# A change to a kernel

A Trainium2 kernel in raw Bass. Each change is traced through the code before it is run; then its result is given, and at the end why.

## The inputs

From the reference program:

~~~python
D_MODEL = 1024
BATCH = 1
SEQ = 256
DEPTH = 2
DEC_BATCH = 1
DEC_SEQ = 32
PAST_LEN = 512
CHUNK = 64
PLE_DIM = 256
MLA_HEADS = 8
NOPE_DIM = 64
ROPE_DIM = 32
V_DIM = 64
Q_LORA = 384
KV_LORA = 256
ROPE_THETA = 10000.0
Q_BLOCK = 128
ATTN_SCALE = (NOPE_DIM + ROPE_DIM) ** -0.5
HG_HEADS = 4
HG_DK = 128
HG_DV = 128
HG_FDIM = HG_HEADS * HG_DK
HG_IDIM = HG_HEADS * HG_DV
HG_BLOCK = 16
N_GROUPS = 4
EXPERTS_PER_GROUP = 8
N_EXPERTS = N_GROUPS * EXPERTS_PER_GROUP
TOP_K = 2
D_EXPERT = 512
MOE_BLOCK = 128
DN_ALPHA = (2 * DEPTH) ** 0.25
DN_BETA = (8 * DEPTH) ** -0.25
EPS = 1e-6
SPLITS = (Q_LORA, KV_LORA, ROPE_DIM, HG_FDIM, HG_FDIM, HG_IDIM, HG_IDIM, D_MODEL, D_MODEL)
D_IN = Q_LORA + KV_LORA + ROPE_DIM + 2 * HG_FDIM + 2 * HG_IDIM + 2 * D_MODEL
kernel_name = 'hybrid_mla_hgrn2_hmoe_stream_step'
~~~

The reference program's inputs, by name, type and shape:

~~~text
x_prompt: float32 [1, 256, 1024]
x_sample: float32 [1, 32, 1024]
p_prompt: float32 [2, 1, 256, 256]
p_sample: float32 [2, 1, 32, 256]
cache_ckv: float32 [2, 1, 512, 256]
cache_krope: float32 [2, 1, 512, 32]
state_hgrn: float32 [2, 1, 4, 128, 128]
ln0_g: float32 [1024]
ln0_b: float32 [1024]
w_in: float32 [2, 1024, 4768]
q_norm: float32 [2, 384]
w_uq: float32 [2, 384, 768]
kv_norm: float32 [2, 256]
w_uk: float32 [2, 256, 8, 64]
w_uv: float32 [2, 256, 8, 64]
hg_lb: float32 [2, 512]
hg_norm: float32 [2, 512]
w_br_a: float32 [2, 512, 1024]
w_br_b: float32 [2, 512, 1024]
w_out: float32 [2, 1024, 1024]
ln1_g: float32 [2, 1024]
ln1_b: float32 [2, 1024]
w_router_group: float32 [2, 1024, 4]
w_router_expert: float32 [2, 1024, 32]
w_e_gate: float32 [2, 32, 1024, 512]
w_e_up: float32 [2, 32, 1024, 512]
w_e_down: float32 [2, 32, 512, 1024]
w_ple: float32 [2, 256, 1024]
w_ple_gate: float32 [2, 1024, 1024]
ln2_g: float32 [2, 1024]
ln2_b: float32 [2, 1024]
~~~

## The kernel

This version passes the check below. Parts that the changes do not touch are left out, as marked.

~~~python
import numpy as np
import concourse.bass as bass
from concourse import mybir
from contextlib import ExitStack
F32 = mybir.dt.float32
I32 = mybir.dt.int32
U32 = mybir.dt.uint32
ALU = mybir.AluOpType
ACT = mybir.ActivationFunctionType
AX = mybir.AxisListType
D = 1024
SEQ, DEC, PAST = 256, 32, 512
DEPTH = 2
# ... lines 14 to 18 left out
EXPERTS, GROUPS, PER_GROUP = 32, 4, 8
# ... lines 20 to 25 left out
P = 128
NT = [128, 128, 32]
T0 = [0, 128, 256]
T = 288
KEYS = PAST + DEC
LEVELS = 7
RING, SLOT = 8, 2048
# ... lines 33 to 35 left out
QUAD, QUADS, CAP = 4, EXPERTS // 4, 32
# ... lines 37 to 40 left out
def constants():
# ... lines 42 to 60 left out
    for i in range(3):
        pos = (np.arange(P) + (T0[i] if i < 2 else PAST)).astype(np.float32)
        ang = pos[:, None] * inv[None, :].astype(np.float32)
        cs, sn = np.cos(ang), np.sin(ang)
        c[:, C_ROPE + 64 * i:C_ROPE + 64 * (i + 1)] = np.concatenate([cs, cs, -sn, sn], 1)
    return c
def mask_rows():
    r = np.zeros((2, 2, SEQ), np.float32)
# ... lines 69 to 72 left out
def chunk_order(a):
    return np.ascontiguousarray(a.reshape(a.shape[:-1] + (P, 8)).swapaxes(-1, -2).reshape(a.shape))
# ... lines 75 to 100 left out
PIECES = weight_pieces()
MOE_PIECES = [(w, h, e) for w in ("eg", "eu", "ed") for h in range(2) for e in range(QUAD)]
LAYER_PIECES = len(PIECES) + QUADS * len(MOE_PIECES)
OFF = dict(cq=(0, 384), kv=(384, 672), f=(672, 1184), q=(1184, 1696), i=(1696, 2208), g=(2208, 2720),
# ... lines 105 to 123 left out
def gated_tensor_jobs():
    out = []
    main, side = 0, 0
    def enter(*jobs):
        nonlocal main
        for job in jobs:
            out.append((job, main % 6))
            main += 1
    def gates(place):
        nonlocal side
        for job in gates_done_at(place):
            out.append((job, 6 + side % 2))
# ... lines 136 to 155 left out
MIX_JOBS = [(("wo", 0, 2), 0), (("wo", 1, 2), 1), (("wo", 0, 0), 2), (("wo", 1, 0), 3), (("t1", 2, 0), 4), (("t1", 2, 1), 5),
            (("rt", 2), 7), (("t1", 0, 0), 0), (("t1", 0, 1), 1), (("wo", 0, 1), 6), (("rt", 0), 3),
            (("rk", 2), 4), (("rk", 0), 5), (("wo", 1, 1), 2), (("t1", 1, 0), 0), (("t1", 1, 1), 1), (("rt", 1), 3),
            (("pl", 0, 2), 2), (("pg", 0, 2), 5), (("rk", 1), 4), (("XT0", 0), 6), (("XT0", 1), 7), (("cnt",), 3)]
MIX_ORDER = [2, 0, 1]
# ... lines 161 to 167 stand in the diff
    tokens = [(("XT", 0), 2), (("XT", 1), 3)] if g < QUADS - 1 else []
    combine = [(job, b) for job, b in zip(COMBINE_JOBS, (7, 0, 1, 2, 3))]
    j = [(("G",), 0)] + plain(0, 1, 2, 3) + ([(("ST0",), 4)] if g == 0 else []) + [(("U",), 1)] + plain(1, 0, 7, 0)
# ... lines 171 to 176 stand in the diff
    if g < QUADS - 1:
        j += [(("ST",), 4)]
    return j
class Book:
    def __init__(self):
# ... lines 182 to 188 left out
        for layer in range(DEPTH):
# ... lines 190 to 193 left out
            for g in range(QUADS):
                for job, b in expert_jobs(g):
                    enter((layer,) + job if job[0] in ("pl", "pg", "ST0") else (layer, "moe", g) + job, b)
# ... lines 197 to 204 left out
        self.eng, self.sem, self.n = eng, sem, 0
    def step(self, ins):
        self.n += 1
        ins.then_inc(self.sem, 1)
        self.eng.wait_ge(self.sem, self.n)
# ... lines 210 to 226 left out
def expert_slots(dense):
# ... lines 228 to 234 left out
    for k in range(QUADS * len(MOE_PIECES)):
        half = first_g + k // QUAD
# ... lines 237 to 239 left out
        out.append(i)
        if i != LNW_SLOT:
            turns.append((half, i))
    return out
def first_released(n):
    layer, k = divmod(n, LAYER_PIECES)
    return len(PIECES) <= k < len(PIECES) + QUAD
def in_blocks(n):
    return BEFORE[n] is not None and first_released(BEFORE[n])
def place_pieces():
    slots, fills, before = [], [], []
    count, last = [0] * SLOTS, [None] * SLOTS
    dense = list(range(RING))
    for layer in range(DEPTH):
        order = [dense[k % RING] for k in range(len(PIECES))]
        order += expert_slots(dense)
        for i in order:
            slots.append(i)
            before.append(last[i])
            count[i] += 2 if last[i] is not None and first_released(last[i]) else 1
            fills.append(count[i])
# ... lines 261 to 263 left out
SLOT_OF, FILLS, BEFORE = place_pieces()
LNW_PIECES = [divmod(SLOT_OF[layer * LAYER_PIECES:].index(LNW_SLOT) - len(PIECES), len(MOE_PIECES)) for layer in range(DEPTH)]
assert all(g == 0 and MOE_PIECES[i][0] == "eu" for g, i in LNW_PIECES)
def spare_slots(layer):
    first = layer * LAYER_PIECES + len(PIECES)
    last = {SLOT_OF[first + k]: divmod(k, len(MOE_PIECES)) for k in range(QUADS * len(MOE_PIECES))}
    out = [i - RING for i, (g, k) in sorted(last.items())
           if RING <= i < RING + ARENA_SLOTS and g == QUADS - 1 and MOE_PIECES[k][0] != "ed"]
    assert len(out) > QUAD
    return out[0:QUAD + 1]
SPARE = [spare_slots(layer) for layer in range(DEPTH)]
# ... lines 275 to 277 left out
def build(nc, x_prompt, x_sample, p_prompt, p_sample, cache_ckv, cache_krope, state_hgrn,
# ... lines 279 to 284 left out
    with ctx:
        def sb(name, cols, dt=F32):
            return ctx.enter_context(nc.sbuf_tensor(name, [P, cols], dt))
        def sem(name):
            return ctx.enter_context(nc.semaphore(name))
# ... lines 290 to 294 left out
        def x_chunks(t, first=0, n=D):
# ... lines 296 to 305 left out
        sm = sb("small", 192)
# ... lines 307 to 309 left out
        def carve(start, *shape):
            n = int(np.prod(shape))
# ... lines 312 to 325 left out
        Y = 4320
        qT = carve(Y, HEADS, 256)
        qTs = carve(Y + 2048, HEADS, 32)
        ckv = carve(Y + 2304, 3, KVL)
        ckvT = carve(Y + 3072, 2, T)
        krp = carve(Y + 3648, 3, QK)
        kT = carve(Y + 3936, HEADS, 256)
        fw = carve(Y + 3936, 3, 512)
        val = carve(Y + 5984, 2, 512)
        qlatT = carve(Y + 5984, 2, 256)
        latT = carve(Y + 6496, 2, 256)
        Z = Y + 7008
# ... lines 338 to 360 left out
        mg = carve(H, 3, D)
# ... lines 362 to 370 left out
        acc = carve(0, 2, D)
        acc2 = carve(2 * D, 2 * P)
# ... lines 373 to 375 left out
        selT = carve(3648, T)
# ... lines 377 to 385 left out
        hidT = carve(6080, 4, 128)
        ye = [hid, eh]
        acc_s = carve(4544, D)
        arena_w = [carve(FIRST_SLOT + i * SLOT, SLOT) for i in range(ARENA_SLOTS)]
        extra_w = [[arena_w[i] for i in SPARE[layer][0:QUAD]] for layer in range(DEPTH)]
        more_homes = [arena_w[SPARE[layer][QUAD]] for layer in range(DEPTH)]
        more_hidT = [home[:, 0:512].rearrange("p (c t) -> p c t", c=4) for home in more_homes]
# ... lines 393 to 402 left out
        suf = cst[:, C_SUF:C_SUF + P]
        tri = cst[:, C_TRI:C_TRI + P]
        ones = cst[:, C_ONE:C_ONE + P]
        iota = cst[:, C_IOTA:C_IOTA + 32]
# ... lines 407 to 413 stand in the diff
        ssk = sm[:, 24:27]
        mx = sm[:, 32:48]
        nb = sm[:, 48:64]
        psum_ = sm[:, 64:80]
        prec = sm[:, 80:96]
        oss = sm[:, 96:108]
        mvs = sm[:, 108:114]
        bend = sm[:, 116:128]
# ... lines 422 to 428 stand in the diff
        consts_in = sem("consts_in")
        ident_in = sem("ident_in")
        ln0_in = sem("ln0_in")
        x_in = sem("x_in")
# ... lines 433 to 444 left out
        ln_var = sem("ln_var")
# ... lines 446 to 481 left out
        more_weights = sem("more_weights")
# ... lines 483 to 488 left out
        def job_done(eng, key):
            eng.wait_ge(matmuls_done, book.number(key))
        def job_read(eng, key):
            eng.wait_ge(bank_emptied[book.bank(key)], book.uses(key) + 1)
        def emptied(ins, key):
            return ins.then_inc(bank_emptied[book.bank(key)], 1)
        def bank(key):
            return banks[book.bank(key)]
        def further_passes(eng, layer, turn, body, each_pass=None):
            eng.wait_ge(counts_out, layer + 1)
            fullest = eng.value_load(counts[0:1, 0:1], min_val=0, max_val=T)
            with eng.If(fullest > CAP):
                with eng.Fori(1, MAX_PASS) as k:
                    if each_pass:
                        each_pass()
                    with eng.Fori(0, QUADS) as g:
# ... lines 505 to 518 left out
        def by_chunks(layer):
            return layer < DEPTH - 1
        def sums(layer, t, j):
            if t == 2:
                return acc2[:, P * j:P * j + P]
            return acc[:, t, 512 * j:512 * j + 512]
        def for_sums(layer, t, b):
            return b[:, 0:held(t)]
        def slot(n):
            i = SLOT_OF[n]
            if i < RING:
                return ring[:, i * SLOT:(i + 1) * SLOT]
            if i == LEVEL_SLOT:
                return cst[:, C_LEV:C_LEV + SLOT]
            if i == LB_SLOT:
                return lbr[:, :]
            if i == LNW_SLOT:
                return early
            return xTw[:, 0:SLOT] if i == XT_SLOT else arena_w[i - RING]
# ... lines 538 to 543 left out
        def _(sp):
            def wait_used(n):
                layer, k = divmod(n, LAYER_PIECES)
                if k < len(PIECES):
                    job_done(sp, (layer,) + last_use(PIECES[k]))
# ... lines 549 to 559 stand in the diff
                sp.dma_start(dst, src).then_inc(ring_full[SLOT_OF[n]], 16)
            def await_slot(n):
                layer, k = divmod(n, LAYER_PIECES)
                i = SLOT_OF[n]
                if i >= RING and (BEFORE[n] is None or BEFORE[n] < layer * LAYER_PIECES):
                    if i == LEVEL_SLOT:
                        job_read(sp, (layer, "A", 2, HH - 1, 0))
                    elif i == XT_SLOT:
                        job_done(sp, (layer, "pg", 1, 2))
                    elif i == LNW_SLOT:
                        sp.wait_ge(ln_out, 3 * (2 * layer + 1) + 3)
                    else:
                        job_done(sp, (layer, "mT", 2, 1))
                        sp.wait_ge(stored, 16 * 8 * (layer + 1))
                elif BEFORE[n] is not None:
                    wait_used(BEFORE[n])
            for t in range(3):
                src = x_prompt[0, T0[t]:T0[t] + P, :] if t < 2 else x_sample[0]
                sp.dma_start(x[0:NT[t], t, :], src).then_inc(x_in, 16)
            sp.dma_start(lnw[:, 0, :], ln0_g.partition_broadcast(P)).then_inc(ln0_in, 16)
            sp.dma_start(lnw[:, 1, :], ln0_b.partition_broadcast(P)).then_inc(ln0_in, 16)
            sp.dma_start(ident, consts[:, C_ID:C_ID + P]).then_inc(ident_in, 16)
            for layer in range(DEPTH):
# ... lines 583 to 589 stand in the diff
                    src = experts[w][g * QUAD + e:g * QUAD + e + 1, :, h, :].rearrange("e p n -> p e n")
                    load(layer * LAYER_PIECES + len(PIECES) + k, 1, SLOT, src)
                def load_blocks(ks):
                    for c in range(2):
# ... lines 594 to 607 stand in the diff
                            w, h, e = MOE_PIECES[i]
                            n = layer * LAYER_PIECES + len(PIECES) + k
# ... lines 610 to 616 stand in the diff
                    if key == ("pg", 1, 1):
                        for k in range(early_pieces):
                            load_expert(k)
                    name = key[0]
                    if layer and key == ("uq", 0):
                        wait_used(LEVELS_GONE)
                        sp.dma_start(cst_c[:, C_LEV:C_END], consts[:, C_LEV:C_END]).then_inc(consts_in, 16)
                    if n == RING // 2:
                        sp.dma_start(cst_c[:, C_ID + P:C_END], consts[:, C_ID + P:C_END]).then_inc(consts_in, 16)
# ... lines 626 to 628 left out
                    elif name in ("ga", "gb"):
                        a = OFF[name][0] + 512 * key[1]
                        load(n, 4, 512, win[:, 4 * key[2]:4 * key[2] + 4, a:a + 512])
                    elif name == "uq":
                        load(n, 3, 384, w_uq[layer].rearrange("(p c) n -> p c n", c=3)[:, :, 384 * key[1]:384 * key[1] + 384])
                    elif name in ("uk", "uv"):
                        w = w_uk if name == "uk" else w_uv
                        load(n, 2, 512, w[layer].rearrange("(p c) h n -> p c (h n)", c=2))
                    elif name in ("bra", "brb"):
                        w = w_br_a if name == "bra" else w_br_b
                        load(n, 4, 512, w[layer].rearrange("(c p) n -> p c n", p=P)[:, :, 512 * key[1]:512 * key[1] + 512])
                    elif name in ("wo", "pg"):
                        w = w_out if name == "wo" else w_ple_gate
                        v = w[layer].rearrange("(c p) n -> p c n" if name == "wo" else "(p c) n -> p c n", c=8)
                        load(n, 4, 512, v[:, 4 * key[2]:4 * key[2] + 4, 512 * key[1]:512 * key[1] + 512])
                    else:
# ... lines 645 to 656 stand in the diff
            pool.wait_ge(zeroed, 1)
            pool.memset(eps_col, EPS).then_inc(eps_set, 1)
            def load_ln(k, g_row, b_row):
                pool.wait_ge(ln_out, 3 * k)
                pool.dma_start(lnw[:, 0, :], g_row.partition_broadcast(P)).then_inc(lnw_in, 16)
                pool.dma_start(lnw[:, 1, :], b_row.partition_broadcast(P)).then_inc(lnw_in, 16)
            for layer in range(DEPTH):
# ... lines 664 to 675 left out
                for t in range(3):
                    job_read(pool, (layer, "kv", t))
                    dst = ckv_p[layer, 0, T0[t]:T0[t] + P, :] if t < 2 else ckv_s[layer, 0]
                    pool.dma_start(dst, ckv[0:NT[t], t, :]).then_inc(stored, 16)
                    pool.wait_ge(kr_out, 3 * layer + t + 1)
                    dst = krope_p[layer, 0, T0[t]:T0[t] + P, :] if t < 2 else krope_s[layer, 0]
# ... lines 682 to 702 left out
                job_done(pool, (layer, "moe", 0, "U"))
                load_ln(2 + 2 * layer, ln2_g[layer], ln2_b[layer])
                pool.wait_ge(stored, 16 * 8 * (layer + 1))
            for t in range(3):
                pool.wait_ge(ln_out, 3 * 2 * DEPTH + t + 1)
                dst = y_prompt[0, T0[t]:T0[t] + P, :] if t < 2 else y_sample[0]
                pool.dma_start(dst, x[0:NT[t], t, :]).then_inc(stored, 16)
            pool.wait_ge(stored, 16 * (8 * DEPTH + 3))
        @block.tensor
        def _(pe):
            def open_bank(key):
                if book.uses(key):
                    pe.wait_ge(bank_emptied[book.bank(key)], book.uses(key))
                return bank(key)
            def arrived(n):
                pe.wait_ge(ring_full[SLOT_OF[n]], 16 * FILLS[n])
            def done(ins, n=1):
                return ins.then_inc(matmuls_done, n)
            def mm(out, lhsT, rhs, first, last):
                return pe.matmul(out, lhsT, rhs, start=first, stop=last, skip_group_check=True)
            def project(layer, key, tiles, lhs, width, names, blocks=4, turned=None):
                ns = [piece_number(layer, nm) for nm in names]
                for n in ns:
                    arrived(n)
                for t in tiles:
                    b = open_bank((layer,) + key + (t,))
                    k = 0
                    for n in ns:
                        w = slot(n)[:, 0:blocks * width].rearrange("p (c n) -> p c n", c=blocks)
                        for c in range(blocks):
                            if turned and c == 0:
                                job_read(pe, (layer, turned, t, k // blocks))
                            first, last = k == 0, k == blocks * len(ns) - 1
                            tokens = lhs[:, k, T0[t]:T0[t] + NT[t]]
                            for cols, out in cuts(b, t, width):
                                ins = mm(out, tokens, w[:, c, cols], first, last)
                            k += 1
                    done(ins)
            def project_half(layer, key, t, lhs, names, h):
                n = piece_number(layer, names[h])
                arrived(n)
                b = open_bank((layer,) + key + (t,)) if h == 0 else bank((layer,) + key + (t,))
                w = slot(n).rearrange("p (c n) -> p c n", c=4)
                for c in range(4):
                    ins = mm(b[0:NT[t], :], lhs[:, 4 * h + c, T0[t]:T0[t] + NT[t]], w[:, c, :], h + c == 0, h + c == 4)
                if h == 1:
                    done(ins)
            def transposes(layer, key, parts, wait=None):
                b = open_bank((layer,) + key)
                for a, m, src in parts:
                    ins = pe.transpose(b[0:m, a:a + src.shape[0]], src, ident[0:src.shape[0], 0:src.shape[0]])
                done(ins)
# ... lines 755 to 759 left out
            for layer in range(DEPTH):
# ... lines 761 to 1017 left out
                def plain_low(j, t):
                    n = piece_number(layer, ("pl",))
                    arrived(n)
                    w = slot(n).rearrange("p (c n) -> p c n", c=2)
                    b = open_bank((layer, "pl", j, t))
                    for c in range(2):
                        for cols, out in cuts(b, t):
                            ins = mm(out, pT[:, c, T0[t]:T0[t] + NT[t]],
                                     w[:, c, 512 * j + cols.start:512 * j + cols.stop], c == 0, c == 1)
                    done(ins)
# ... lines 1028 to 1036 left out
                def rank(t):
                    pe.wait_ge(route_out, 3 * layer + MIX_ORDER.index(t) + 1)
                    b = open_bank((layer, "rk", t))
                    for k, s in enumerate(MIX_ORDER[0:MIX_ORDER.index(t)]):
                        mm(b[0:NT[t], 0:32], ones[0:NT[s], 0:NT[t]], route[0:NT[s], s, :], k == 0, False)
                    done(mm(b[0:NT[t], 0:32], tri[0:NT[t], 0:NT[t]], route[0:NT[t], t, :], t == MIX_ORDER[0], True))
                def gather_first(tiles):
                    for h in range(2):
                        key = (layer, "XT0", h)
                        b = open_bank(key) if tiles[0] == MIX_ORDER[0] else bank(key)
                        for t in tiles:
                            for c in range(4):
                                k = 4 * h + c
                                ins = mm(b[:, c * P:(c + 1) * P], x[0:NT[t], t, k * P:k * P + P], sel[0:NT[t], t, :],
                                         t == MIX_ORDER[0] and c == 0, t == MIX_ORDER[2])
                        if tiles[-1] == MIX_ORDER[2]:
                            done(ins)
# ... lines 1054 to 1071 left out
                pe.wait_ge(sel_out, QUADS * layer + 1)
                gather_first((1,))
                b = open_bank((layer, "cnt"))
                for t in range(3):
                    ins = mm(b[0:1, 0:32], ones[0:NT[t], 0:1], route[0:NT[t], t, :], t == 0, t == 2)
                done(ins)
                def combine_sample(b, choice=selT, rows=ye):
                    for j in range(2):
                        for e in range(4):
                            ins = mm(b[DEC * e:DEC * e + DEC, P * j:P * j + P], choice[:, T0[2]:T], rows[j][:, P * e:P * e + P], True, True)
                    return ins
                def gather(keys):
                    for h in range(2):
                        b = open_bank(keys[h])
                        for t in range(3):
                            for c in range(4):
                                k = 4 * h + c
                                ins = mm(b[:, c * P:(c + 1) * P], x[0:NT[t], t, k * P:k * P + P], sel[0:NT[t], t, :],
                                         t + c == 0, t == 2)
                        done(ins)
                def transpose_choice(key):
                    b = open_bank(key)
                    for t in range(3):
                        ins = pe.transpose(b[:, T0[t]:T0[t] + NT[t]], selw[0:NT[t], t, :], ident[0:NT[t], 0:NT[t]])
                    done(ins)
                def more(g, n):
                    phase = lambda ins: ins.then_inc(more_matmuls, 1)
                    pe.wait_ge(more_chosen, n + 1)
                    for h in range(2):
                        for c in range(4):
                            k = 4 * h + c
                            for t in range(3):
                                mm(banks[h][:, c * P:(c + 1) * P], x[0:NT[t], t, k * P:k * P + P], sel[0:NT[t], t, :], t == 0, t == 2)
                    for t in range(3):
                        ins = pe.transpose(banks[2][:, T0[t]:T0[t] + NT[t]], selw[0:NT[t], t, :], ident[0:NT[t], 0:NT[t]])
                    phase(ins)
                    pe.wait_ge(more_read, n * 5 + 1)
                    for m in range(2):
                        for h in range(2):
                            pe.wait_ge(more_weights, n * 384 + 64 * (2 * m + h + 1))
                            for c in range(4):
                                for e in range(QUAD):
                                    ins = mm(banks[3 + m][32 * e:32 * e + 32, :], xeT[:, 4 * h + c, 32 * e:32 * e + 32],
                                             extra_w[layer][e][:, c * 512:(c + 1) * 512], h + c == 0, h + c == 4)
                            phase(ins)
                    pe.wait_ge(more_read, n * 5 + 2)
                    for c in range(4):
# ... lines 1119 to 1131 stand in the diff
                        for j in range(2):
                            mm(banks[2 * t + j][:, :], more_selT[layer][:, T0[t]:T0[t] + P], (hid, more_eh[layer])[j], True, True)
                    phase(combine_sample(banks[4], more_selT[layer], (hid, more_eh[layer])))
                    pe.wait_ge(more_read, n * 5 + 5)
                first = layer * LAYER_PIECES + len(PIECES)
                for g in range(QUADS):
                    key = lambda *k: (layer, "moe", g) + k
                    tokens = [key("XT", h) for h in range(2)]
                    def first_layer(name, m):
                        b = open_bank(key(name))
                        for h in range(2):
                            if name == "G":
                                job_read(pe, (layer, "XT0", h) if g == 0 else (layer, "moe", g - 1, "XT", h))
                            ns = [first + len(MOE_PIECES) * g + 8 * m + 4 * h + e for e in range(QUAD)]
                            for n in ns:
                                arrived(n)
                            for c in range(4):
                                for e in range(QUAD):
                                    ins = mm(b[32 * e:32 * e + 32, :], xeT[:, 4 * h + c, 32 * e:32 * e + 32],
                                             slot(ns[e])[:, c * 512:(c + 1) * 512], h + c == 0, h + c == 4)
                                if name == "G" and g == 0 and h == 0 and c == 1:
                                    ins.then_inc(block_used, 1)
                            if h == 0:
                                ins.then_inc(halves_used, 1)
                        done(ins)
                    first_layer("G", 0)
                    if g == 0:
                        plain(0, 1)
                        pe.wait_ge(selw_out, QUADS * layer + 1)
                        transpose_choice((layer, "ST0"))
                    first_layer("U", 1)
                    if g == 0:
                        plain(1, 0)
                    elif g < QUADS - 1:
                        pe.wait_ge(sel_out, QUADS * layer + 2 + g)
                        gather(tokens)
                    job_read(pe, key("U"))
                    b = open_bank(key("hT"))
                    for c in range(4):
                        ins = pe.transpose(b[:, c * P:(c + 1) * P], hid[:, c:DE:4], ident)
                    done(ins)
                    job_read(pe, key("hT"))
                    if g == QUADS - 1:
                        for job in COMBINE_JOBS + [("Y", 0), ("Y", 1), ("XT", 0), ("XT", 1)]:
# ... lines 1176 to 1208 stand in the diff
                        gather(tokens)
                    if g < QUADS - 1:
                        pe.wait_ge(selw_out, QUADS * layer + 2 + g)
                        transpose_choice(key("ST"))
        @block.scalar
        def _(act):
# ... lines 1215 to 1219 left out
            def layer_norm(k, tiles=range(3)):
                for t in tiles:
                    act.wait_ge(ln_var, ln_place(k, t))
                    n = NT[t]
                    rstd(ln_rs[0:n, t:t + 1], mvs[0:n, 2 * t + 1:2 * t + 2], 1.0, n, ln_rstd)
            def read_x(key_name, layer, t, halves):
                for h in halves:
# ... lines 1227 to 1229 left out
                    emptied(act.copy(xT[:, 4 * h:4 * h + 4, T0[t]:T0[t] + NT[t]], src), key)
            def norm_and_turn(k, layer, behind_first=None):
                for t in range(3):
                    layer_norm(k, (t,))
                    if layer < DEPTH:
# ... lines 1235 to 1244 left out
            for layer in range(DEPTH):
# ... lines 1246 to 1291 left out
                def early_gate(name, j, t):
                    key, w = (layer, name, j, t), held(t)
                    job_done(act, key)
                    emptied(act.copy(dict(ga=gate_a, gb=gate_b)[name][j][t][:, 0:w], bank(key)[:, 0:w]), key)
# ... lines 1296 to 1300 left out
                for t in range(3):
# ... lines 1302 to 1304 left out
                    emptied(act.copy(ckvT[:, :, T0[t]:T0[t] + NT[t]], src), key)
# ... lines 1306 to 1378 left out
                emptied(act.copy(aT[:, :, T0[2]:T], bank(key)[:, 0:128].rearrange("p (c t) -> p c t", c=4)), key)
# ... lines 1380 to 1396 left out
                for t in range(3):
# ... lines 1398 to 1426 left out
                    emptied(act.copy(oT[:, :, T0[t]:T0[t] + n], bank(key)[:, :].rearrange("p (h t) -> p h t", h=HH)[:, :, 0:n]), key)
                for name, j, t in GATE_ORDER:
                    z = dict(ga=gate_a, gb=gate_b)[name][j][t][:, 0:held(t)]
# ... lines 1430 to 1441 left out
                for t in MIX_ORDER:
                    n = NT[t]
                    act.wait_ge(route_e, 3 * layer + MIX_ORDER.index(t) + 1)
# ... lines 1445 to 1448 left out
                def read_tokens(key):
                    job_done(act, key)
                    emptied(act.copy(xeT[:, 0:4, :], bank(key)[:, :].rearrange("p (c t) -> p c t", c=4)), key)
                def read_choice(key):
# ... lines 1453 to 1459 stand in the diff
                        for e in range(QUAD):
                            src = experts[r // 2][bass.ds(g * QUAD + e, 1), :, r % 2, :].rearrange("e p n -> p (e n)")
                            act.dma_start(extra_w[layer][e], src).then_inc(more_weights, 16)
                        if r == 2:
                            act.activation(more_eh[layer], banks[3][:, :], ACT.Silu).then_inc(more_gated, 1)
                for g in range(QUADS):
                    key = (layer, "moe", g, "G")
# ... lines 1467 to 1472 left out
                    elif g < QUADS - 1:
                        read_tokens((layer, "moe", g, "XT", 0))
                    key = (layer, "moe", g, "hT")
                    job_done(act, key)
                    emptied(act.copy(hidT[:, :, :], bank(key)[:, :].rearrange("p (c t) -> p c t", c=4)), key)
                    if g == QUADS - 1:
                        further_passes(act, layer, turn, more)
                        logs_and_exps()
                    key = (layer, "moe", g, "Y", 0)
                    job_done(act, key)
                    emptied(act.copy(ye[0], bank(key)[:, :]), key)
                    if g == 0:
# ... lines 1485 to 1487 left out
                        read_tokens((layer, "moe", g, "XT", 0))
                    if g < QUADS - 1:
                        read_choice((layer, "moe", g, "ST"))
# ... lines 1491 to 1496 left out
                    ins.then_inc(sample_moved, 1)
                norm_and_turn(2 + 2 * layer, layer + 1, move_sample)
        @block.vector
        def _(dve):
# ... lines 1501 to 1514 stand in the diff
                parts = [slice(0, 512), slice(512, 1024)] if first_half else [slice(0, 1024)]
                for cols in parts:
                    ins = dve.scalar_tensor_tensor(src[0:n, cols], src[0:n, cols], mvs[0:n, 2 * t:2 * t + 1], lnw[0:n, 0, cols],
                                                   ALU.subtract, ALU.mult)
# ... lines 1519 to 1526 left out
            def read_x(key_name, layer, dst, tiles=range(3)):
                for t in tiles:
# ... lines 1529 to 1532 left out
                    emptied(dve.tensor_copy(dst[:, 4:8, T0[t]:T0[t] + n], src), key)
# ... lines 1534 to 1549 left out
            for layer in range(DEPTH):
# ... lines 1551 to 1599 left out
                for t in range(3):
# ... lines 1601 to 1604 left out
                    dve.tensor_copy(cqT[:, :, T0[t]:T0[t] + n], b[:, 0:384].rearrange("p (c t) -> p c t", c=3)[:, :, 0:n])
                    if t < 2:
                        ins = dve.tensor_copy(kT[NOPE:QK, :, T0[t]:T0[t] + P], bcast(b[NOPE:QK, 384:512], 1, HEADS))
# ... lines 1608 to 1740 left out
                def gate_ready(name, j, t):
                    dve.wait_ge(early_gates, 12 * layer + GATE_ORDER.index((name, j, t)) + 1)
# ... lines 1743 to 1797 left out
                def choose_tile(t, ranks):
                    n = NT[t]
                    s4 = sel[0:n, t, :].rearrange("p (e s) -> p e s", e=QUAD)
                    return dve.tensor_tensor(s4, bcast(places[0:n, :], 1, QUAD), bcast(ranks, 2, CAP), ALU.is_equal)
                def place_tile(t):
                    key = (layer, "rk", t)
                    job_done(dve, key)
                    ins = choose_tile(t, bank(key)[0:NT[t], 0:QUAD])
# ... lines 1806 to 1825 left out
                def choose(first):
                    for t in range(3):
                        ins = choose_tile(t, posm[0:NT[t], t, first])
                    return ins
                def weigh(first):
                    for t in range(3):
                        n = NT[t]
                        s4 = sel[0:n, t, :].rearrange("p (e s) -> p e s", e=QUAD)
                        w4 = selw[0:n, t, :].rearrange("p (e s) -> p e s", e=QUAD)
                        ins = dve.tensor_tensor(w4, s4, bcast(wsel[0:n, t, first], 2, CAP), ALU.mult)
# ... lines 1836 to 1840 left out
                for t in range(3):
# ... lines 1842 to 1844 left out
                    dve.wait_ge(route_v, 3 * layer + MIX_ORDER.index(t) + 1)
# ... lines 1846 to 1852 left out
                dve.wait_ge(sel_out, QUADS * layer + 1)
                weigh(slice(0, QUAD)).then_inc(selw_out, 1)
                key = (layer, "cnt")
                job_done(dve, key)
                step(dve.reduce_max(rsm[0:1, 0, 1:9], bank(key)[0:1, 0:32].rearrange("p (q e) -> p q e", e=QUAD), AX.X))
# ... lines 1858 to 1872 left out
                def add_job(g, job):
                    key = (layer, "moe", g) + job
                    a, src = acc2, bank(key)[:, 0:2 * P]
                    if job[1] < 2:
# ... lines 1877 to 1887 stand in the diff
                        ins = dve.tensor_scalar(posm[0:NT[t], t, :], posm[0:NT[t], t, :], float(-CAP), None, ALU.add)
                    dve.drain()
                def more(g, n):
                    choose(bass.ds(g * QUAD, QUAD))
                    dve.drain()
                    weigh(bass.ds(g * QUAD, QUAD)).then_inc(more_chosen, 1)
                    dve.wait_ge(more_matmuls, n * 9 + 2)
                    for h in range(2):
                        dve.tensor_copy(xeT[:, 4 * h:4 * h + 4, :], banks[h][:, :].rearrange("p (c t) -> p c t", c=4))
                    dve.tensor_copy(more_selT[layer][:, 0:T], banks[2][:, 0:T]).then_inc(more_read, 1)
                    dve.wait_ge(more_gated, n + 1)
                    dve.wait_ge(more_matmuls, n * 9 + 6)
                    dve.tensor_tensor(hid[:, :], more_eh[layer], banks[4][:, :], ALU.mult).then_inc(more_read, 1)
                    dve.wait_ge(more_matmuls, n * 9 + 7)
                    dve.tensor_copy(more_hidT[layer][:, :, :], banks[5][:, :].rearrange("p (c t) -> p c t", c=4)).then_inc(more_read, 1)
                    dve.wait_ge(more_matmuls, n * 9 + 9)
                    dve.tensor_copy(hid[:, :], banks[6][:, :])
                    dve.tensor_copy(more_eh[layer], banks[7][:, :]).then_inc(more_read, 1)
                    dve.wait_ge(more_matmuls, n * 9 + 10)
                    for t in range(2):
                        for j in range(2):
                            a = sums(layer, t, j)
                            dve.tensor_tensor(a, a, for_sums(layer, t, banks[2 * t + j]), ALU.add)
                    a = acc2
                    dve.tensor_tensor(a, a, banks[4][:, 0:2 * P], ALU.add).then_inc(more_read, 1)
                    dve.wait_ge(more_read, n * 5 + 5)
                gated(0, 2)
                for g in range(QUADS):
                    job_done(dve, (layer, "moe", g, "G"))
                    if g < QUADS - 1:
                        quad = slice((g + 1) * QUAD, (g + 2) * QUAD)
                        choose(quad).then_inc(sel_out, 1)
# ... lines 1920 to 1922 left out
                        dve.wait_ge(sel_out, QUADS * layer + g + 2)
                        weigh(quad).then_inc(selw_out, 1)
                    job_read(dve, (layer, "moe", g, "G"))
                    key = (layer, "moe", g, "U")
# ... lines 1927 to 1929 left out
                        gated(1, 0)
                    elif g < QUADS - 1:
                        read_tokens((layer, "moe", g, "XT", 1))
                    if g == QUADS - 1:
# ... lines 1934 to 1939 stand in the diff
                    if g == 0:
                        gated(0, 0)
                        gated(1, 1)
                        gated(1, 2)
                        for j in range(2):
                            job_read(dve, (layer, "pl", j, 2))
                    if g < QUADS - 1:
                        for job in COMBINE_JOBS:
                            add_job(g, job)
                    else:
                        add_and_norm(0)
                        add_job(g, ("C", 2))
                        job_read(dve, (layer, "moe", g, "C", 2))
                        dve.sem_inc(sums_ready, 1)
                        add_and_norm(1)
                    if g == 0:
                        read_tokens((layer, "moe", g, "XT", 1))
# ... lines 1957 to 1963 left out
_NAMES = ['x_prompt', 'x_sample', 'p_prompt', 'p_sample', 'cache_ckv', 'cache_krope', 'state_hgrn', 'ln0_g', 'ln0_b',
          'w_in', 'q_norm', 'w_uq', 'kv_norm', 'w_uk', 'w_uv', 'hg_lb', 'hg_norm', 'w_br_a', 'w_br_b', 'w_out',
          'ln1_g', 'ln1_b', 'w_router_group', 'w_router_expert', 'w_e_gate', 'w_e_up', 'w_e_down', 'w_ple',
          'w_ple_gate', 'ln2_g', 'ln2_b']
_OUTS = [(1, SEQ, D), (1, DEC, D), (DEPTH, 1, SEQ, KVL), (DEPTH, 1, SEQ, ROPE), (DEPTH, 1, HH, DK, DK),
         (DEPTH, 1, DEC, KVL), (DEPTH, 1, DEC, ROPE), (DEPTH, 1, HH, DK, DK)]
def kernel(**inputs):
# ... lines 1971 to 1973 left out
    arrays = {f"in_{n}": np.ascontiguousarray(inputs[n]) for n in _NAMES}
    for n in ("x_prompt", "x_sample", "ln0_g", "ln0_b", "ln1_g", "ln1_b", "w_out"):
        arrays[f"in_{n}"] = chunk_order(arrays[f"in_{n}"])
    for n in ("ln2_g", "ln2_b", "w_ple", "w_ple_gate", "w_e_down"):
        rows = arrays[f"in_{n}"]
        arrays[f"in_{n}"] = np.concatenate([chunk_order(rows[:-1]), rows[-1:]])
    for n in ("p_prompt", "p_sample"):
# ... lines 1981 to 1986 stand in the diff
    arrays["in_w_uk_turned"] = np.ascontiguousarray(arrays["in_w_uk"].reshape(DEPTH, P, 2, HEADS, NOPE).transpose(0, 4, 3, 2, 1))
    args = [nc.dram_tensor(n, a.shape, mybir.dt.from_np(a.dtype), kind="ExternalInput").ap() for n, a in arrays.items()]
    args += [nc.dram_tensor(f"out_{i}", s, F32, kind="ExternalOutput").ap() for i, s in enumerate(_OUTS)]
    build(nc, *args)
    r = run_bass_kernel_spmd(nc, [arrays], core_ids=[0])
    return tuple(r.results[0][f"out_{i}"] for i in range(len(_OUTS)))
~~~

## The check

Each version is built for the chip and then run in the instruction-level simulator with its race detector on. The run must end, and the outputs must be finite and agree with the reference within bounds. A version can fail by a data race, a semaphore race, a deadlock, NaN or inf, wrong values, a read of memory that it has not written, or a refusal by the build. The simulator fills memory that was never written with NaN and refuses most reads of bytes that still belong to an earlier tile. The race detector takes semaphore waits and drains, with what follows from them, as order. Queue order serves between TensorE's matmuls and transposes, except in the row-tile case below; on another engine it does not order a compute instruction's write after an earlier compute instruction's read, whatever the distance. It also counts as data races, when nothing orders them, two engines on one PSUM bank and 32-partition quadrant, reads included; two matmuls from different row tiles of one tiling mode into one bank and quadrant; and two Pool instructions in which different Q7 cores both read or both write the same 16 partitions, the cores being counted from each operand's start partition. A wait on an engine's compute instruction covers its earlier compute instructions. Most reads of SBUF or PSUM bytes last written under another tensor's name are refused, padding included.

## Change 1, to the kernel above

~~~diff
--- before.py
+++ after.py
@@ -161,7 +161,7 @@
 BANKS = 8
 JOBS = tensor_jobs()
 GATED_JOBS = gated_tensor_jobs()
-COMBINE_JOBS = [("C", t, j) for t in range(2) for j in range(2)] + [("C", 2)]
+COMBINE_JOBS = [("C", t, j) for j in range(2) for t in range(2)] + [("C", 2)]
 def expert_jobs(g):
     def plain(j, t, b, c):
         return [(("pl", j, t), b), (("pg", j, t), c)] if g == 0 else []
@@ -171,6 +171,8 @@
     if g:
         j += tokens
     j += [(("hT",), 4)]
+    if g == QUADS - 1:
+        return j + [(("Y", 0), 5)] + combine[0:2] + [(("Y", 1), 6)] + combine[2:]
     j += [(("Y", 0), 5), (("Y", 1), 6)] + plain(0, 0, 7, 0) + plain(1, 1, 1, 2) + plain(1, 2, 3, 4) + combine
     if not g:
         j += tokens
@@ -407,7 +409,7 @@
         places = sm[:, 128:160]
         eps_col = sm[:, 0:1]
         ssq = sm[:, 1:4]
-        ln_st = sm[:, 4:16]
+        ln_st = [sm[:, 4:16], sm[:, 160:172], sm[:, 4:16]]
         ln_mv = sm[:, 16:18]
         ln_rs = sm[:, 18:21]
         ln_nm = sm[:, 21:24]
@@ -422,7 +424,7 @@
         banks = [ctx.enter_context(nc.psum_tensor(f"bank{b}", [P, 512], F32)) for b in range(BANKS)]
         ring_full = [sem(f"ring_full{i}") for i in range(SLOTS)]
         halves_used = sem("halves_used")
-        last_full = sem("last_full")
+        last_full = [sem(f"last_full{j}") for j in range(2)]
         block_used = sem("block_used")
         matmuls_done = sem("matmuls_done")
         bank_emptied = [sem(f"bank_emptied{b}") for b in range(BANKS)]
@@ -549,11 +551,13 @@
                     return
                 quad, i = divmod(k - len(PIECES), len(MOE_PIECES))
                 w, h, _ = MOE_PIECES[i]
-                if h == 0:
-                    order = ("eg", "eu", "ed").index(w) + 1
-                    sp.wait_ge(halves_used, 3 * (QUADS * layer + quad) + order)
+                if w == "ed":
+                    job_done(sp, (layer, "moe", quad, "Y", h))
+                elif h == 0:
+                    order = ("eg", "eu").index(w) + 1
+                    sp.wait_ge(halves_used, 2 * (QUADS * layer + quad) + order)
                 else:
-                    job_done(sp, (layer, "moe", quad) + dict(eg=("G",), eu=("U",), ed=("Y", 1))[w])
+                    job_done(sp, (layer, "moe", quad) + dict(eg=("G",), eu=("U",))[w])
             def load(n, c, cols, src):
                 await_slot(n)
                 dst = slot(n)[:, 0:c * cols].rearrange("p (c n) -> p c n", c=c)
@@ -583,7 +587,7 @@
                 win = w_in[layer].rearrange("(p c) n -> p c n", c=8)
                 experts = dict(eg=w_e_gate[layer].rearrange("e (p h c) n -> e p h (c n)", p=P, h=2),
                                eu=w_e_up[layer].rearrange("e (p h c) n -> e p h (c n)", p=P, h=2),
-                               ed=w_e_down[layer].rearrange("e (p h c) n -> e p h (c n)", p=P, h=2))
+                               ed=w_e_down[layer].rearrange("e p j c n -> e p j (c n)"))
                 def load_expert(k):
                     g, i = divmod(k, len(MOE_PIECES))
                     w, h, e = MOE_PIECES[i]
@@ -594,14 +598,14 @@
                         if c == 0:
                             sp.wait_ge(block_used, layer + 1)
                         else:
-                            sp.wait_ge(halves_used, 3 * QUADS * layer + 1)
+                            sp.wait_ge(halves_used, 2 * QUADS * layer + 1)
                         for k in ks:
                             g, i = divmod(k, len(MOE_PIECES))
                             w, h, e = MOE_PIECES[i]
                             n = layer * LAYER_PIECES + len(PIECES) + k
                             src = experts[w][g * QUAD + e, :, h, D * c:D * c + D]
                             sp.dma_start(slot(n)[:, D * c:D * c + D], src).then_inc(ring_full[SLOT_OF[n]], 16)
-                def load_last(ks):
+                def load_last(j, ks):
                     for c in range(2):
                         for k in ks:
                             g, i = divmod(k, len(MOE_PIECES))
@@ -610,7 +614,7 @@
                             if c == 0:
                                 await_slot(n)
                             src = experts[w][g * QUAD + e, :, h, D * c:D * c + D]
-                            sp.dma_start(slot(n)[:, D * c:D * c + D], src).then_inc(last_full if c else ring_full[SLOT_OF[n]], 16)
+                            sp.dma_start(slot(n)[:, D * c:D * c + D], src).then_inc(last_full[j] if c else ring_full[SLOT_OF[n]], 16)
                 early_pieces = ARENA_SLOTS + 2
                 for key in PIECES:
                     n = piece_number(layer, key)
@@ -645,12 +649,14 @@
                         load(n, 2, D, w_ple[layer].rearrange("(p c) n -> p c n", c=2))
                 ks = [k for k in range(QUADS * len(MOE_PIECES)) if in_blocks(layer * LAYER_PIECES + len(PIECES) + k)]
                 assert ks == list(range(ks[0], ks[0] + QUAD)) and ks[0] >= early_pieces
-                for k in range(early_pieces, QUADS * len(MOE_PIECES) - QUAD):
+                for k in range(early_pieces, QUADS * len(MOE_PIECES) - 2 * QUAD):
                     if k == ks[0]:
                         load_blocks(ks)
                     if k not in ks:
                         load_expert(k)
-                load_last(range(QUADS * len(MOE_PIECES) - QUAD, QUADS * len(MOE_PIECES)))
+                for j in range(2):
+                    k = QUADS * len(MOE_PIECES) - QUAD * (2 - j)
+                    load_last(j, range(k, k + QUAD))
         @block.gpsimd
         def _(pool):
             pool.memset(sm[:, :], 0.0).then_inc(zeroed, 1)
@@ -1119,13 +1125,12 @@
                         ins = pe.transpose(banks[5][:, c * P:(c + 1) * P], hid[:, c:DE:4], ident)
                     phase(ins)
                     pe.wait_ge(more_read, n * 5 + 3)
-                    for h in range(2):
-                        pe.wait_ge(more_weights, n * 384 + 64 * (4 + h + 1))
-                        for c in range(2):
-                            for j in range(2):
-                                for e in range(QUAD):
-                                    ins = mm(banks[6 + j][32 * e:32 * e + 32, :], more_hidT[layer][:, 2 * h + c, 32 * e:32 * e + 32],
-                                             extra_w[layer][e][:, c * D + 512 * j:c * D + 512 * j + 512], h + c == 0, h + c == 2)
+                    for j in range(2):
+                        pe.wait_ge(more_weights, n * 384 + 64 * (4 + j + 1))
+                        for c in range(4):
+                            for e in range(QUAD):
+                                ins = mm(banks[6 + j][32 * e:32 * e + 32, :], more_hidT[layer][:, c, 32 * e:32 * e + 32],
+                                         extra_w[layer][e][:, c * 512:c * 512 + 512], c == 0, c == 3)
                         phase(ins)
                     pe.wait_ge(more_read, n * 5 + 4)
                     for t in range(2):
@@ -1176,33 +1181,35 @@
                             job_read(pe, (layer, "moe", g - 1) + job)
                         job_read(pe, key("G"))
                         further_passes(pe, layer, turn, more)
-                    ys = [open_bank(key("Y", j)) for j in range(2)]
-                    for h in range(2):
-                        ns = [first + len(MOE_PIECES) * g + 16 + 4 * h + e for e in range(QUAD)]
+                    def last_layer(j):
+                        b = open_bank(key("Y", j))
+                        ns = [first + len(MOE_PIECES) * g + 16 + 4 * j + e for e in range(QUAD)]
                         for n in ns:
                             arrived(n)
-                        for c in range(2):
-                            if g == QUADS - 1 and h == 1 and c == 1:
-                                pe.wait_ge(last_full, 16 * QUAD * (layer + 1))
-                            for j in range(2):
-                                for e in range(QUAD):
-                                    ins = mm(ys[j][32 * e:32 * e + 32, :], hidT[:, 2 * h + c, 32 * e:32 * e + 32],
-                                             slot(ns[e])[:, c * D + 512 * j:c * D + 512 * j + 512], h + c == 0, h + c == 2)
-                                if h == 1 and c == 1:
-                                    done(ins)
-                        if h == 0:
-                            ins.then_inc(halves_used, 1)
+                        for c in range(4):
+                            if g == QUADS - 1 and c == 2:
+                                pe.wait_ge(last_full[j], 16 * QUAD * (layer + 1))
+                            for e in range(QUAD):
+                                ins = mm(b[32 * e:32 * e + 32, :], hidT[:, c, 32 * e:32 * e + 32],
+                                         slot(ns[e])[:, c * 512:c * 512 + 512], c == 0, c == 3)
+                        done(ins)
+                    def combine(j):
+                        job_read(pe, key("Y", j))
+                        for t in range(2):
+                            b = open_bank(key("C", t, j))
+                            done(mm(b[:, :], selT[:, T0[t]:T0[t] + P], ye[j], True, True))
+                    last_layer(0)
+                    if g < QUADS - 1:
+                        last_layer(1)
                     if g == 0:
                         plain(0, 0)
                         plain(1, 1)
                         plain(1, 2)
                     job_read(pe, (layer, "ST0") if g == 0 else (layer, "moe", g - 1, "ST"))
-                    for k in (("Y", 0), ("Y", 1)):
-                        job_read(pe, key(*k))
-                    for t in range(2):
-                        for j in range(2):
-                            b = open_bank(key("C", t, j))
-                            done(mm(b[:, :], selT[:, T0[t]:T0[t] + P], ye[j], True, True))
+                    combine(0)
+                    if g == QUADS - 1:
+                        last_layer(1)
+                    combine(1)
                     done(combine_sample(open_bank(key("C", 2))))
                     if g == 0:
                         pe.wait_ge(sel_out, QUADS * layer + 2 + g)
@@ -1453,7 +1460,8 @@
                     job_done(act, key)
                     emptied(act.copy(selT[:, 0:T], bank(key)[:, 0:T]), key)
                 read_tokens((layer, "XT0", 0))
-                experts = [w[layer].rearrange("e (p h c) n -> e p h (c n)", p=P, h=2) for w in (w_e_gate, w_e_up, w_e_down)]
+                experts = [w[layer].rearrange("e (p h c) n -> e p h (c n)", p=P, h=2) for w in (w_e_gate, w_e_up)]
+                experts.append(w_e_down[layer].rearrange("e p j c n -> e p j (c n)"))
                 def more(g, n):
                     for r in range(6):
                         act.wait_ge(more_matmuls, n * 9 + 1 + (0, 2, 3, 4, 5, 7)[r])
@@ -1501,14 +1509,14 @@
             steps = Steps(dve, vec_step)
             step = steps.step
             def half_stats(t, src, h):
-                return dve.bn_stats(ln_st[0:NT[t], 6 * h:6 * h + 6], src[0:NT[t], 512 * h:512 * h + 512])
+                return dve.bn_stats(ln_st[t][0:NT[t], 6 * h:6 * h + 6], src[0:NT[t], 512 * h:512 * h + 512])
             def layer_norm(k, t, src, first_half=None):
                 half_stats(t, src, 0)
                 step(half_stats(t, src, 1))
                 normalize(k, t, src, first_half)
             def normalize(k, t, src, first_half=None):
                 n, at = NT[t], ln_place(k, t)
-                dve.bn_aggr(mvs[0:n, 2 * t:2 * t + 2], ln_st[0:n, :]).then_inc(ln_var, 1)
+                dve.bn_aggr(mvs[0:n, 2 * t:2 * t + 2], ln_st[t][0:n, :]).then_inc(ln_var, 1)
                 if at == 3 * k + 1:
                     dve.wait_ge(*((lnw_in, 32 * k) if k else (ln0_in, 32)))
                 dve.wait_ge(ln_var, at)
@@ -1877,11 +1885,12 @@
                         a, src = sums(layer, job[1], job[2]), for_sums(layer, job[1], bank(key))
                     job_done(dve, key)
                     emptied(dve.tensor_tensor(a, a, src, ALU.add), key)
+                def add_last(t, j):
+                    add_job(QUADS - 1, ("C", t, j))
+                    job_read(dve, (layer, "moe", QUADS - 1, "C", t, j))
+                    step(half_stats(t, acc[:, t, :], j))
                 def add_and_norm(t):
-                    for j in range(2):
-                        add_job(QUADS - 1, ("C", t, j))
-                        job_read(dve, (layer, "moe", QUADS - 1, "C", t, j))
-                        step(half_stats(t, acc[:, t, :], j))
+                    add_last(t, 1)
                     normalize(2 + 2 * layer, t, acc[:, t, :], None if t else x_half)
                 def next_pass():
                     for t in range(3):
@@ -1934,6 +1943,8 @@
                         for job in COMBINE_JOBS:
                             job_read(dve, (layer, "moe", g - 1) + job)
                         further_passes(dve, layer, turn, more, next_pass)
+                        for t in range(2):
+                            add_last(t, 0)
                     key = (layer, "moe", g, "Y", 1)
                     job_done(dve, key)
                     emptied(dve.tensor_copy(ye[1], bank(key)[:, :]), key)
@@ -1981,6 +1992,8 @@
         rows = arrays[f"in_{n}"]
         arrays[f"in_{n}"] = np.ascontiguousarray(rows.reshape(DEPTH, rows.shape[2], P, 2).transpose(0, 2, 3, 1))
     arrays["in_cache_krope"] = np.ascontiguousarray(arrays["in_cache_krope"][:, 0].swapaxes(-1, -2))
+    down = arrays["in_w_e_down"].reshape(DEPTH, EXPERTS, P, 4, 2, 512)
+    arrays["in_w_e_down"] = np.ascontiguousarray(down.transpose(0, 1, 2, 4, 3, 5))
     arrays["in_consts"] = constants()
     arrays["in_masks"] = mask_rows()
     arrays["in_cache_turned"] = np.ascontiguousarray(arrays["in_cache_ckv"].reshape(DEPTH, PAST, P, 2).transpose(0, 2, 3, 1))
~~~

### Trace

1. Hunks in diff order.
- COMBINE_JOBS becomes j-major: (0,0),(1,0),(0,1),(1,1),(2), on banks 7,0,1,2,3.
- `expert_jobs`, last quad only: Y0, C00, C10, Y1, C01, C11, C2.
- `ln_st`: three views, of which `sm[:, 160:172]` is new.
- `last_full`: two semaphores.
- `wait_used`: `halves_used` has 2 per quad; "ed" waits for Y j.
- `experts["ed"]`: new DRAM view.
- `load_blocks`: factor 2. `load_last(j, ks)`: called twice, and the main loop stops 4 pieces earlier.
- PE `more`: down projection per j.
- PE main: `last_layer(j)`, `combine(j)`.
- ACT: `experts` list. DVE: indexed `ln_st`, `add_last`, early adds at the last quad.
- Host: `in_w_e_down` is permuted.

2. Host layout. `chunk_order` has kept the shape (DEPTH, 32, 512, 1024). The reshape to (DEPTH, 32, 128, 4, 2, 512) puts row 4p+c and column 512j+n at [p,c,j,n]; the transpose gives [p,j,c,n]. The view `"e p j c n -> e p j (c n)"` is then 2048 contiguous floats per (e,p,j), which is one SLOT. `hidT[:, c]` comes from `hid[:, c:DE:4]`, so partition p holds hidden 4p+c, matching row 4p+c. Block `[:, c*512:c*512+512]` is chunk c of half j. The four accumulations c=0..3 cover all 512 rows, as h,c did before with 2h+c. The dict key keeps its position, so argument order holds. Values agree.

3. PSUM accumulation. `mm(b[32*e:32*e+32, :], ..., c == 0, c == 3)`: each e is its own quadrant of one bank, with start once at c=0. The Trainium skill's PSUM page says a first matmul clears the bank in the quadrants it writes, so the four groups do not disturb each other. All 128 contraction rows are used, so no different row tiles arise.

4. Job numbering: does PE issue in Book order? For g=0 the Book gives Y0, Y1, plain(0,0), plain(1,1), plain(1,2), C00, C10, C01, C11, C2, tokens, ST; PE runs `last_layer(0)`, `last_layer(1)`, the plains, `combine(0)`, `combine(1)`, sample, `gather`, `transpose_choice`. For g=3 it is the same without the plains, with tokens after U. For g=7 `tokens` is empty, and PE runs Y0, C00, C10, Y1, C01, C11, C2, then neither gather nor ST. `combine[0:2]` is banks 7,0 and `combine[2:]` is 1,2,3. Every number and bank matches.

5. `halves_used`. The increment remaining is `if h == 0: ins.then_inc(halves_used, 1)` in `first_layer`, for G then U: two per quad. Layer 0 quad 0: values 1, 2. Layer 0 quad 7: 15, 16. Layer 1 quad 0 G: 17, and `2 * QUADS * layer + 1` is 17. `wait_used` gives 2*(8*layer+quad)+1 or +2. The removed third increment has no waiter left: "ed" now uses `job_done(..., "Y", h)`, and h there is the piece's j. Pieces of j are read only by `last_layer(j)`, whose last matmul carries `done`; TensorE completes matmuls in order, so all four experts are finished.

6. Loads. There are 8*24=192 expert pieces. The main loop ends before 184; `load_last(0, 184..187)` and `load_last(1, 188..191)` follow. Piece 184 is i=16, "ed" h=0; 188 is i=20, h=1. With c=0, each adds 16 to its slot's `ring_full`, which agrees with one FILLS step; c=1 adds 4*16=64 to `last_full[j]`. PE waits `16 * QUAD * (layer + 1)`: 64, then 128, before c=2, which is column 1024, exactly D. Could the layer 1 increments reach the layer 0 wait? SP awaits slots used in layer 1 first, after PE passed the wait. Each target needs all four DMAs, so partial counts do not satisfy it.
Can SP block? The j=0 loads go out before any wait for j=1 slots, and Y0 needs only the former. `combine(0)` needs no later load. That closes the cycle question, as far as the placement shown allows.

7. `more`. PE phases: gather 1, gate/up 5, transpose 6, j=0 7, j=1 8, combine 9. ACT waits base 1 plus (0,2,3,4,5,7): r=5 overwrites `extra_w` after phase 7, which now is all j=0 reads. PE waits `64 * (4 + j + 1)`: 320, 384 out of 384. DVE waits +9 for banks 6 and 7, that is phase 8. ACT's view index `r % 2` selects j for "ed". Consistent.

8. `ye` and `selT`. Y0 goes to `ye[0]` (hid) by ACT after `job_done` Y0, and all hT transposes precede it on PE. Y1 goes to eh by DVE after Y1. `combine(0)` waits Y0 read, `combine(1)` Y1 read. The earlier reader of eh, the DVE product for hid, was followed by PE work on hT and Y1, so the wait on Y1 orders the write after that read. For the next quad, G's and U's completion on PE covers the old combine reads. The skipped wait on Y1 before `combine(0)` protects nothing `combine(0)` reads.

9. Bank reuse at g=7: C10 now takes bank 0, last held by G; `open_bank` waits for ACT's release. C00 takes 7, held by C00 of quad 6. C01 takes 1, last U, released by DVE before hT. C11 and C2 take 2 and 3, whose quad 6 contents DVE has drained through the COMBINE_JOBS reads. Could any add read a bank PE is writing? Bank 7 and bank 0 are read by DVE while PE writes bank 6, and before it writes 1, 2, 3. No shared bank. At g=0, banks 0, 1, 2 held pg and pl results; gated(0,0) and gated(1,1) precede the adds on DVE, so C00 and C01 become available without a cycle.

10. DVE at g=7. After `further_passes`, `add_last(0,0)` and `add_last(1,0)` wait C00 and C10. Those need the ST read of quad 6 (ACT, earlier) and Y0 copied by ACT; ACT finishes `further_passes` and `logs_and_exps` without waiting on these adds in the visible lines. Then DVE copies Y1, PE runs `combine(1)`, and `add_and_norm(0)` follows. PE's Y1 does not wait for DVE's adds. No cycle.
Each add is followed by `job_read`, so bn_stats sees completed sums; `step` orders it before the in-place normalization. `further_passes` ends with its own wait, and quad 6 adds are awaited before it.

11. Statistics buffers. t=0's first half sits in `sm[:, 4:10]` while t=1's goes to `sm[:, 160:166]`: without the split t=1 would destroy t=0. t=2 shares with t=0; `bn_aggr` increments `ln_var` and DVE waits for `at` before a later bn_stats. In the order 2,0,1 the same wait separates t=2 from t=0. Bounds: 172 of 192 columns. Is 160:172 used by another name? The visible views end at 160, but parts of the definitions are left out; the printed lines show no overlap. The pool memset writes all of `sm` under the same tensor name.

12. Semaphores rise by one; the Trainium skill gives 256 per core. SLOTS is left out, so the total cannot be formed. SBUF does not grow.

13. Weighing. The riskiest new accesses are the early adds and statistics at the last quad, closed by `job_read(dve, (layer, "moe", QUADS - 1, "C", t, j))` with `step` and the separate `ln_st[t]`. The weight layout, job order and semaphore counts agree. What remains is the unseen use of columns 160:172. The forecast is that the version passes.

Verdict before the run: it passes the check (chance of passing: 88 in 100).

### Result

The version passed the check. It also gave the right result on a Trainium2 chip.

## Why change 1 passed

A near version failed with a semaphore race:

~~~text
SemaphoreRace: PE (I-4525) waits for semaphore $123 last_full >= 64, which can be met by SP (I-514) (incremented it to 16), SP (I-515) (incremented it to 32), SP (I-516) (incremented it to 48), SP (I-517) (incremented it to 64) and also by SP (I-526) (incremented it to 80), SP (I-527) (incremented it to 96), SP (I-528) (incremented it to 112), SP (I-529) (incremented it to 128): on hardware the wait may pass after either.
~~~

From that version to this one:

~~~diff
--- before.py
+++ after.py
@@ -425,5 +425,5 @@
         ring_full = [sem(f"ring_full{i}") for i in range(SLOTS)]
         halves_used = sem("halves_used")
-        last_full = sem("last_full")
+        last_full = [sem(f"last_full{j}") for j in range(2)]
         block_used = sem("block_used")
         matmuls_done = sem("matmuls_done")
@@ -606,5 +606,5 @@
                             src = experts[w][g * QUAD + e, :, h, D * c:D * c + D]
                             sp.dma_start(slot(n)[:, D * c:D * c + D], src).then_inc(ring_full[SLOT_OF[n]], 16)
-                def load_last(ks):
+                def load_last(j, ks):
                     for c in range(2):
                         for k in ks:
@@ -615,5 +615,5 @@
                                 await_slot(n)
                             src = experts[w][g * QUAD + e, :, h, D * c:D * c + D]
-                            sp.dma_start(slot(n)[:, D * c:D * c + D], src).then_inc(last_full if c else ring_full[SLOT_OF[n]], 16)
+                            sp.dma_start(slot(n)[:, D * c:D * c + D], src).then_inc(last_full[j] if c else ring_full[SLOT_OF[n]], 16)
                 early_pieces = ARENA_SLOTS + 2
                 for key in PIECES:
@@ -657,5 +657,5 @@
                 for j in range(2):
                     k = QUADS * len(MOE_PIECES) - QUAD * (2 - j)
-                    load_last(range(k, k + QUAD))
+                    load_last(j, range(k, k + QUAD))
         @block.gpsimd
         def _(pool):
@@ -1189,5 +1189,5 @@
                         for c in range(4):
                             if g == QUADS - 1 and c == 2:
-                                pe.wait_ge(last_full, 16 * QUAD * (2 * layer + j + 1))
+                                pe.wait_ge(last_full[j], 16 * QUAD * (layer + 1))
                             for e in range(QUAD):
                                 ins = mm(b[32 * e:32 * e + 32, :], hidT[:, c, 32 * e:32 * e + 32],
~~~

The easiest place to break was the last quad's down weights. Each half's second block arrives by four DMAs of 16, and `last_layer(j)` must not read columns from 1024 on before all four have landed. The passing version counts each half on its own semaphore, `.then_inc(last_full[j] if c else ring_full[SLOT_OF[n]], 16)`, and waits `pe.wait_ge(last_full[j], 16 * QUAD * (layer + 1))`: 64 in layer 0, 128 in layer 1.

The near version put both halves on one `last_full` and waited for `16 * QUAD * (2 * layer + j + 1)`. Its message shows the consequence: the wait for 64 can be met by SP I-514 to I-517 and also by I-526 to I-529. Eight DMAs were in flight with nothing ordering the second four's increments behind PE's first wait or behind the first four's increments. The message states the rule, "on hardware the wait may pass after either". The Trainium skill's DMA page agrees: engines finish independently, and two DMAs in flight on one semaphore can fill each other's count.

With two semaphores, only four DMAs per layer feed each. Layer 1's increments follow layer 0's wait, since the layer 1 pieces wait on later PE work. The new weight order, the job order and the two `halves_used` counts per quad also agree.

The trace in hindsight. The forecast was right. Step 6 holds the deciding point: "Each target needs all four DMAs, so partial counts do not satisfy it." It does not say that one shared semaphore would have let the other half's DMAs fill the count; the near version's message shows that.

Step 9 is incomplete in one place: "At g=0, banks 0, 1, 2 held pg and pl results". Under `plain(0, 0, 7, 0) + plain(1, 1, 1, 2) + plain(1, 2, 3, 4)`, banks 7 and 3 held pl results too, and C00 takes bank 7, C2 bank 3. `open_bank` covers them as well.

Steps 6, 11 and 12 rested partly on left-out lines: slot placement, other views of `sm`, and SLOTS. The pass settles the doubt about columns 160:172 for these runs.

To carry over. When a transfer is split into groups that are awaited in turn, check whether a later group's increments are ordered after the earlier wait or after the increments it counts; if neither, add such an order or give each group its own semaphore.
